# A change to a kernel

A Trainium2 kernel in raw Bass. Each change is traced through the code before it is run; then its result is given, and at the end why.

## The inputs

From the reference program:

~~~python
D_MODEL = 1024
BATCH = 1
SEQ = 256
DEPTH = 1
MEM_LEN = 256
EPS = 1e-6
LRU_WIDTH = 512
LRU_BLOCKS = 8
LRU_BLOCK = LRU_WIDTH // LRU_BLOCKS
CONV_WIDTH = 4
LRU_C = 8.0
MLA_HEADS = 8
QK_NOPE = 64
QK_ROPE = 32
QK_HEAD = QK_NOPE + QK_ROPE
V_DIM = 64
Q_LORA = 256
KV_LORA = 128
MLA_WIDTH = MLA_HEADS * V_DIM
ROPE_THETA = 10000.0
Q_BLOCK = 128
MIX_WIDTH = LRU_WIDTH + MLA_WIDTH
OFF_Y = LRU_WIDTH
OFF_CQ = 2 * LRU_WIDTH
OFF_CKV = OFF_CQ + Q_LORA
OFF_KR = OFF_CKV + KV_LORA
IN_COLS = OFF_KR + QK_ROPE
MEM_HEADS = 4
MEM_HEAD_DIM = 128
MEM_WIDTH = MEM_HEADS * MEM_HEAD_DIM
D_FF = 2816
FFN_CONV = 3
DEPTH_2 = 2
HEAD_DIM = 64
N_ATTN_HEADS = D_MODEL // HEAD_DIM
N_DIFF_HEADS = N_ATTN_HEADS // 4
DIL_GROUPS = ((128, 1), (512, 4), (2048, 16))
HEADS_PER_DIL = (N_ATTN_HEADS - N_DIFF_HEADS) // len(DIL_GROUPS)
N_DIL_HEADS = HEADS_PER_DIL * len(DIL_GROUPS)
DIL_WIDTH = N_DIL_HEADS * HEAD_DIM
DIFF_QK_DIM = HEAD_DIM // 2
DIFF_V_WIDTH = N_DIFF_HEADS * HEAD_DIM
def setup_inputs(seed=0):
    out = dict(first_inputs(seed))
    for name, value in second_inputs(seed + 1).items():
        if name != "x":
            out[name + "_2"] = value
    return out
def setup_inputs(seed=0):
    import zlib
    import numpy as np
    out = dict(_drawn_inputs(seed))
    spreads = {}
    factors = {'lru_b_a': 8.0,
     'lru_b_i': 8.0,
     'mem_attn_norm': 6.776,
     'mem_norm': 3.802,
     'mem_q_norm': 3.429,
     'mem_k_norm': 3.421,
     'ffn_conv_b': 3.707,
     'attn_norm_2': 2.848,
     'dil_q_gain_2': 8.0,
     'dil_k_gain_2': 8.0,
     'diff_q_gain_2': 8.0,
     'diff_k_gain_2': 5.434,
     'diff_lambda_q2_2': 6.539,
     'diff_lambda_k2_2': 2.824,
     'diff_out_gain_2': 24.886,
     'hgrn_norm_2': 33.785,
     'hgrn_out_gain_2': 109.476,
     'ffn_norm_2': 8.0,
     'moe_norm_2': 7.232}
    for name, (base, spread) in spreads.items():
        noise = np.random.default_rng([zlib.crc32(name.encode()), seed]).standard_normal(out[name].shape)
        drawn = base * np.exp(spread * noise) if base else spread * noise
        out[name] = __import__('jax').numpy.asarray(drawn.astype(out[name].dtype))
    for name, factor in factors.items():
        out[name] = (out[name] * factor).astype(out[name].dtype)
    return out
~~~

## The kernel

This version passes the check below. Parts that the changes do not touch are left out, as marked.

~~~python
import math
import numpy as np
import concourse.bass as bass
from concourse import mybir
F32 = mybir.dt.float32
I32 = mybir.dt.int32
U32 = mybir.dt.uint32
ALU = mybir.AluOpType
ACT = mybir.ActivationFunctionType
AX = mybir.AxisListType.X
P = 128
S = 256
WORK = 13312
TT = S // P
D = 1024
KD = D // P
EPS = 1e-6
HALF = 512
# ... lines 19 to 22 left out
LC = LRU_W // P
Q_LORA, KV_LORA, ROPE = 256, 128, 32
HEADS, NOPE, QK, VD = 8, 64, 96, 64
# ... lines 26 to 29 left out
DIL_HEADS = 12
DIFF_HEADS = 4
HG_HEADS, CHUNK = 8, 64
NE, FE = 8, 3584
ECH = FE // HALF
E_UNITS = 6 * ECH
LAM_INIT = 0.8 - 0.6 * math.exp(-0.3 * 0)
FAR = 1.0e32
def offsets(sizes):
    at, out = 0, {}
# ... lines 40 to 58 left out
UNITS_AT, N_FIXED = offsets([("w_in", 4), ("w_in_tail", 2), ("w_mem_kv", 4), ("w_uq", 1), ("w_ukv", 1), ("w_out", 4),
                             ("w_mem_q", 2), ("w_mem_o", 2), ("w_up", FT), ("w_down", FT // 2), ("attn_w_in", 12),
                             ("attn_w_out", 4), ("ffn_gate_up", FT), ("ffn_w_down", FT // 2), ("hgrn_w_in", 16),
                             ("hgrn_w_out", 4)])
# ... lines 63 to 66 left out
for _c in range(ECH + 1):
    if _c < ECH:
        EXPERT_ORDER += [("gate", _c, 0), ("gate", _c, 1), ("up", _c, 0), ("up", _c, 1)]
# ... lines 70 to 78 stand in the diff
    def sb(name, shape, dt=F32):
# ... lines 80 to 85 left out
    hTh = sb("hTh", [KD, S], F32R)
    hTl = sb("hTl", [KD, S], F32R)
    hP = nc.alloc_sbuf_tensor_at("hP", [P, KD, S], F32, offset=hT_at)
    xn = sb("xn", [TT, D])
# ... lines 90 to 97 left out
    work_r = nc.alloc_sbuf_tensor_at("work_r", [P, WORK], F32R, offset=work_at)
    work_b = nc.alloc_sbuf_tensor_at("work_b", [P, 2 * WORK], mybir.dt.bfloat16, offset=work_at)
    ps = nc.alloc_psum_tensor("ps", [P, 8, HALF], F32)
# ... lines 101 to 105 left out
    def area(at, *shape, of=None):
        n = int(np.prod(shape))
        assert at + n <= WORK
        v = (work if of is None else of)[:, at:at + n]
        if len(shape) == 2:
            v = v.rearrange("p (a b) -> p a b", a=shape[0])
        if len(shape) == 3:
            v = v.rearrange("p (a b c) -> p a b c", a=shape[0], b=shape[1])
        return v
    def const(name, n, at=0):
        return consts[:, CONST[name] + at:CONST[name] + at + n]
    def col(name, c, n=1):
        return cols[:, COLS[name] + c:COLS[name] + c + n]
    def row(name, n):
        return rows[:, ROWS[name]:ROWS[name] + n]
# ... lines 121 to 123 left out
    SHARED = {
        "oT_hi": dict(mla=4, mem=2, attn=4, hgrn=4), "hid_hi": dict(ffn=FT, ffn2=FT), "hid": dict(ffn=FT, ffn2=FT),
        "att_scores": (16, 8, 20), "att_max": (16, 8, 20), "att_probs": (16, 8, 20),
        "att_transposed": (16, 8, 16), "att_probsT": (16, 8, 16), "att_weighted": (16, 8, 16), "att_out": (16, 8, 16),
        "qkT_ps": dict(mla=8, mem=4, attn=8), "qkT": dict(mla=8, mem=8, attn=8),
        "oT_ps": dict(mla=2, mem=2, attn=4, hgrn=4), "oT": dict(mla=4, mem=2, attn=4, hgrn=4),
        "x_change": dict(mixer=7, memory=5, ffn=14, attn=7, ffn2=14, hgrn=7),
        "ms": dict(lru=1, latent=1, mem_k=1, mla_head=2, mla=1, mem_q=1, attn_head=4, diff=1, hgrn=2),
        "std": dict(lru=1, latent=1, mem_k=1, mla_head=2, mla=1, mem_q=1, attn_head=4, diff=1, hgrn=2),
        "gu": dict(ffn=FT, ffn2=FT), "gated_sigmoid": dict(ffn=FT, ffn2=FT), "gated_read": dict(ffn=FT, ffn2=FT),
    }
    place = {}
    for shared, parts in SHARED.items():
# ... lines 137 to 140 left out
    def sem(name):
        shared = place.get(name, (name, 0))[0]
        if shared not in sems:
            sems[shared] = nc.alloc_semaphore(shared)
        return sems[shared]
    def reached(name, value):
        return sem(name), value + place.get(name, (name, 0))[1]
# ... lines 148 to 181 left out
    aqk = [area(1024 * j, TT, HALF) for j in range(4)]
    av = [area(4096 + 512 * j, TT, 256) for j in range(4)]
# ... lines 184 to 195 stand in the diff
    kstT = hP[:, 0:4, :]
# ... lines 197 to 213 left out
    ssq, msum, std, rstd = tiny(16), tiny(16), tiny(16), tiny(16)
# ... lines 215 to 239 left out
    SCORE_BANK = (0, 1, 6)
    att = {}
    for s, at in ATT_AT.items():
        n = len(UNITS[s])
        att[s] = dict(s=[area(at + 256 * b, S) for b in range(3)], p=[area(at + 768 + 256 * b, S) for b in range(3)],
                      pT=[area(at + 1536 + 256 * b, S) for b in range(2)],
# ... lines 246 to 260 stand in the diff
    sp = {k: tiny(8) for k in ("a", "b", "c", "s", "s2", "p", "out")}
    lat = {k: tiny(4) for k in ("ssq", "ms", "std", "r")}
    osq = {k: tiny(2) for k in ("ssq", "ms", "std", "r")}
    heads_st = [sb(f"heads_st{i}", [64]) for i in range(3)]
# ... lines 265 to 269 left out
    attn_ms, attn_std = junk[:, 128:208], junk[:, 208:288]
# ... lines 271 to 282 left out
    def counted(ins, name, by=1):
# ... lines 284 to 286 left out
    def _(pe):
# ... lines 288 to 292 left out
        def split_product(out, terms, first=True, last=True, ready=None):
            for j, (sh, sl, mh, ml) in enumerate(terms):
                if ready is not None:
                    ready(j)
                nc.tensor.matmul(out, sh, mh, start=(first and j == 0), stop=False)
                nc.tensor.matmul(out, sh, ml, start=False, stop=False)
                ins = nc.tensor.matmul(out, sl, mh, start=False, stop=(last and j == len(terms) - 1))
            return ins
        def by_k(w, k, n):
            return [p[:, 0:k * n].rearrange("p (k n) -> p k n", k=k) for p in w]
        def accumulate(out, pairs, first=True, last=True):
# ... lines 304 to 372 left out
        def token_major(name, n0, srch, srcl, banks, width=HALF):
# ... lines 374 to 428 left out
        for t in range(TT):
            for h in range(2):
                ts, hs = slice(t * P, (t + 1) * P), slice(h * 384, (h + 1) * 384)
# ... lines 432 to 437 left out
        for t in range(TT):
            for h in range(2):
                ts, hs = slice(t * P, (t + 1) * P), slice(h * HALF, (h + 1) * HALF)
# ... lines 441 to 478 left out
        at_in, at_out = UNITS_AT["attn_w_in"], UNITS_AT["attn_w_out"]
# ... lines 480 to 501 stand in the diff
        def attn_turned(j):
            pe.wait_ge(*reached("attn_heads_normed", j + 1))
# ... lines 504 to 509 stand in the diff
                                                  aqk[j][:, t, 256 * i + c * P:256 * i + (c + 1) * P], ident)
                counted(ins, "attn_qkT_ps")
        def score(i):
            g, rs, c, _, _, _ = score_of(i)
            pe.wait_ge(*reached("attn_qkT", 2 * g + 2))
            if i > 0:
                pe.wait_ge(*reached("dil_att_read", i))
            nc.tensor.matmul(ps[:, S_BANK, 0:P], aqT[g][rs, c, 0:P], akT[g][rs, c, 0:P], start=True, stop=True)
# ... lines 518 to 529 stand in the diff
                ins = nc.tensor.transpose(ps[:, PT_BANK, b * P:(b + 1) * P], p[:, b * P:(b + 1) * P], ident)
            counted(ins, "dil_att_transposed")
        def weigh(j):
# ... lines 533 to 564 stand in the diff
            counted(ins, "attn_oT_ps")
        def attn_out(n, q):
# ... lines 567 to 575 stand in the diff
            if q == 3:
                release(at_out + n, "attn_x_change")
# ... lines 578 to 621 stand in the diff
                    lambda k: pe.wait_ge(*reached("ffn2_hid", k + 1)))
# ... lines 623 to 634 left out
        for half in range(2):
# ... lines 636 to 639 left out
            for h in range(4):
                for c in range(4):
                    q0 = 64 * (c % 2)
# ... lines 643 to 657 left out
            for c in range(4):
                q0, t = 64 * (c % 2), c // 2
# ... lines 660 to 693 left out
        before = const("before", P)
# ... lines 695 to 832 left out
    def _(act):
        A = nc.scalar.activation
        made = [0]
        def hi_to(m):
            for n in range(made[0], m):
                act.wait_ge(raw_loaded[n % RAW], 16 * (n // RAW + 1))
                if n >= SPLIT:
                    act.wait_ge(*released[n - SPLIT])
                A(wh[:, n % SPLIT, :], raw[:, n % RAW, :], ACT.Copy).then_inc(sem("hi_made"), 1)
            made[0] = max(made[0], m)
# ... lines 843 to 890 left out
        def oT_high(stage, groups, gain=1.0):
# ... lines 892 to 919 left out
        A(z, z, ACT.Sigmoid, scale=2.0 * math.sqrt(2.0 / math.pi)).then_inc(sem("gelu_sig"), 1)
# ... lines 921 to 988 left out
        for i in range(2):
            act.wait_ge(*reached("mla_head_ms", i + 1))
            A(heads_st[1][:, 16 * i:16 * i + 16], heads_st[0][:, 16 * i:16 * i + 16], ACT.Sqrt).then_inc(sem("mla_head_std"), 1)
        hi_to(UNITS_AT["w_ukv"] + 4)
        for g in range(8):
            act.wait_ge(*reached("mla_qkT_ps", g + 1))
            dst = (mqT if g < 4 else mkT)[0:QK, 2 * (g % 4):2 * (g % 4) + 2, :]
# ... lines 996 to 998 left out
        for t in range(TT):
# ... lines 1000 to 1004 left out
            A(junk[:, 0:HALF], mo[:, t, :], ACT.Square, accum_out=osq["ssq"][:, t:t + 1]).then_inc(sem("mla_ssq"), 1)
# ... lines 1006 to 1025 left out
        for f in range(FT + 2):
# ... lines 1027 to 1040 left out
            if f >= 2:
                j = f - 2
                act.wait_ge(*reached("ffn_product", j + 1))
                A(hidh[:, j, :], sg[j % 4], ACT.Copy).then_inc(sem("ffn_hid_hi"), 1)
        hi_to(UNITS_AT["attn_w_in"] + 2)
# ... lines 1046 to 1076 stand in the diff
              accum_out=dsum[:, n + 1:n + 2]).then_inc(sem("dil_att_probs"), 1)
        def turned(j):
            act.wait_ge(*reached("dil_att_transposed", j + 1))
# ... lines 1080 to 1140 stand in the diff
        for f in range(FT + 1):
# ... lines 1142 to 1145 left out
            if f >= 1:
                j = f - 1
                act.wait_ge(*reached("ffn2_gated_read", j + 1))
                A(hidh[:, j, :], sg[j % 4], ACT.Copy).then_inc(sem("ffn2_hid_hi"), 1)
        hi_to(UNITS_AT["hgrn_w_in"] + 2)
        A(rh[:], col("moe_w_router_2", 0, KD * NE), ACT.Copy).then_inc(sem("router_hi"), 1)
# ... lines 1152 to 1170 left out
        for g in range(24):
# ... lines 1172 to 1187 left out
            else:
                A(gv[:, g % 2, ((g - 20) // 2) * HALF:((g - 20) // 2 + 1) * HALF], ps[:, g % 8, :],
                  ACT.Copy).then_inc(sem("hgrn_in_read"), 1)
            if g % 2 == 1:
                hi_to(UNITS_AT["hgrn_w_in"] + (g // 2 if g < 16 else g - 8) + 4)
        for half in range(2):
# ... lines 1194 to 1205 left out
            for b in range(2):
                act.wait_ge(*reached("hgrn_o", 16 * (half + 1)))
                for t in range(TT):
                    dst = xn[:, t, (4 * half + 2 * b) * P:(4 * half + 2 * b + 2) * P].rearrange("p (a v) -> p a v", a=2)
# ... lines 1210 to 1273 left out
    def _(dve):
        V = nc.vector
        steps = [0]
        def step(ins):
            ins.then_inc(sem("vector_step"), 1)
            steps[0] += 1
            dve.wait_ge(*reached("vector_step", steps[0]))
# ... lines 1281 to 1283 left out
        def lo_to(m):
            for n in range(made[0], m):
                dve.wait_ge(sem("hi_made"), n + 1)
                V.tensor_tensor(wl[:, n % SPLIT, :], raw[:, n % RAW, :], wh[:, n % SPLIT, :].bitcast(F32),
                                ALU.subtract).then_inc(sem("lo_made"), 1)
            made[0] = max(made[0], m)
        def oT_low(stage, groups, gain=1.0):
# ... lines 1291 to 1348 left out
                        step(V.scalar_tensor_tensor(out=s, in0=u["dist"], scalar=-u["slope"], in1=src, op0=ALU.mult,
                                                    op1=ALU.add))
# ... lines 1351 to 1399 left out
        step(V.scalar_tensor_tensor(out=sp["p"], in0=sp["p"], scalar=1.0, in1=sp["s"], op0=ALU.add, op1=ALU.mult))
        step(V.tensor_scalar(sp["c"], sp["c"], 0.0, -8.0, ALU.max, ALU.mult))
        V.scalar_tensor_tensor(out=sp["out"], in0=sp["p"], scalar=-16.0, in1=sp["c"], op0=ALU.mult,
                               op1=ALU.add).then_inc(sem("softplus"), 1)
# ... lines 1404 to 1451 left out
        ins = V.reciprocal(ri[1][:, 2, :], ri[1][:, 0, :])
# ... lines 1453 to 1459 left out
        V.tensor_scalar(lat["ms"][:, 0:2], lat["ssq"][:, 0:2], 1.0 / Q_LORA, EPS, ALU.mult, ALU.add)
        step(V.tensor_scalar(lat["ms"][:, 2:4], lat["ssq"][:, 2:4], 1.0 / KV_LORA, EPS, ALU.mult, ALU.add))
# ... lines 1462 to 1486 left out
        turn = 2.0 * math.pi
# ... lines 1488 to 1546 left out
        V.tensor_scalar(osq["ms"], osq["ssq"], 1.0 / HALF, EPS, ALU.mult, ALU.add).then_inc(sem("mla_ms"), 1)
# ... lines 1548 to 1551 left out
        for c in range(LC):
            dve.wait_ge(*reached("mla_oT_hi", 2 * (c // 2) + 2))
            V.scalar_tensor_tensor(out=hTl[:, LC + c, :], in0=ps[:, c // 2, (c % 2) * S:(c % 2) * S + S],
                                   scalar=col("mla_out_norm", c), in1=hTh[:, LC + c, :].bitcast(F32), op0=ALU.mult,
                                   op1=ALU.subtract).then_inc(sem("mla_oT"), 1)
# ... lines 1557 to 1566 left out
        def low_hidden(stage, j):
            dve.wait_ge(*reached(stage + "_hid_hi", j + 1))
            V.tensor_tensor(hidl[:, j, :], sg[j % 4], hidh[:, j, :].bitcast(F32), ALU.subtract).then_inc(sem(stage + "_hid"), 1)
        norm("ffn_norm", UNITS_AT["w_up"] + 3)
        for f in range(FT + 2):
            if f < FT:
                dve.wait_ge(*reached("ffn_centre", f + 1))
                lo_to(UNITS_AT["w_up"] + f + 4)
                for tap in range(2):
                    for i in range(2):
                        w = col("ffn_conv_w", tap * 2 * 2 * FT + f + i * FT)
                        y, src = cv[f % 4][i], ps[:, f % 4, i * S:(i + 1) * S]
# ... lines 1579 to 1592 left out
        residual("ffn_x_change", 14, UNITS_AT["attn_w_in"])
# ... lines 1594 to 1607 stand in the diff
            V.tensor_scalar(m3[:, :, 0:n // 2], m3[:, :, 0:n // 2], 1.0, EPS * w, ALU.mult, ALU.add)
            V.tensor_scalar(m3[:, :, n // 2:n], m3[:, :, n // 2:n], 1.0 / w, EPS, ALU.mult,
                            ALU.add).then_inc(sem("attn_head_ms"), 1)
        def head_scale(j):
            w, n, ms, sd = head_parts(j)
            dve.wait_ge(*reached("attn_head_std", j + 1))
            step(V.reciprocal(ms, sd))
            heads = aqk[j].rearrange("p t (a b) -> p (t a) b", b=w)
            V.tensor_tensor(heads, heads, ms.unsqueeze(2).to_broadcast([P, TT * n, w]),
                            ALU.mult).then_inc(sem("attn_heads_normed"), 1)
        def biased(i):
            _, _, _, dist, slope, n = score_of(i)
            s = asc[i % 2]
            dve.wait_ge(*reached("dil_att_scores", i + 1))
            if i >= 2:
                dve.wait_ge(*reached("dil_att_probs", i - 1))
            V.scalar_tensor_tensor(out=s, in0=dist, scalar=-slope, in1=ps[:, S_BANK, 0:DIST_W], op0=ALU.mult,
                                   op1=ALU.add).then_inc(sem("dil_att_read"), 1)
# ... lines 1626 to 1646 stand in the diff
                p0, p1 = apr[2 * (h % 2)], apr[2 * (h % 2) + 1]
                V.scalar_tensor_tensor(out=p0[:, 0:P], in0=p1[:, 0:P], scalar=i4[:, 2:3], in1=p0[:, 0:P], op0=ALU.mult,
                                       op1=ALU.add)
                V.scalar_tensor_tensor(out=p0[:, P:], in0=p1[:, P:], scalar=i4[:, 3:4], in1=p0[:, P:], op0=ALU.mult,
# ... lines 1651 to 1666 stand in the diff
            al = alpha[:, 0].rearrange("p (g x) -> p g x", g=3)
# ... lines 1668 to 1670 left out
            V.tensor_tensor(al, a2[:, 0:1].to_broadcast([P, 3, 8]), nm, ALU.subtract).then_inc(sem("alpha_diff"), 1)
        def dilated_mixed():
            sm = dsum[:, 0:24].rearrange("p (g x) -> p g x", g=3)
# ... lines 1674 to 1748 stand in the diff
# ... lines 1749 to 1759 left out
        V.tensor_tensor(rl[:], col("moe_w_router_2", 0, KD * NE), rh[:].bitcast(F32), ALU.subtract).then_inc(sem("router_lo"), 1)
        V.tensor_tensor(lbs["d"], col("hgrn_lb_logits_2", 8, 8), col("hgrn_lb_logits_2", 0, 8),
                        ALU.subtract).then_inc(sem("lb_diff"), 1)
# ... lines 1763 to 1778 left out
        at = UNITS_AT["hgrn_w_in"]
# ... lines 1780 to 1787 left out
        def factors(half, step_):
            hs = slice(4 * half, 4 * half + 4)
            b16 = chunks(gB[:, hs, :])
            if step_ == 0:
                if half == 1:
                    dve.wait_ge(*reached("hgrn_factors", 4))
                V.tensor_tensor(chunks(gD[:]), b16, b16[:, :, CHUNK // 2:CHUNK // 2 + 1].to_broadcast([P, 16, CHUNK]),
                                ALU.subtract).then_inc(sem("hgrn_d1"), 1)
            if step_ == 1:
                dve.wait_ge(*reached("hgrn_eq", 4 * half + 1))
                V.tensor_tensor(gQ[:], gQ[:], gq[:, hs, :], ALU.mult).then_inc(sem("hgrn_factors"), 1)
                dve.wait_ge(*reached("hgrn_eq", 4 * half + 2))
                V.tensor_tensor(gK[:], gK[:], gk[:, hs, :], ALU.mult).then_inc(sem("hgrn_factors"), 1)
# ... lines 1801 to 1810 left out
        def out_norm(half, step_):
            o = xn[:, :, half * HALF:(half + 1) * HALF]
            heads = o.rearrange("p t (h v) -> p t h v", v=P)
            st = [h[:, 8 * half:8 * half + 8] for h in heads_st]
# ... lines 1815 to 1891 left out
        step(V.scalar_tensor_tensor(out=tmp, in0=tmp, scalar=1.0, in1=sel, op0=ALU.add, op1=ALU.mult))
# ... lines 1893 to 1980 left out
def constants():
    c = np.zeros((P, N_CONST), np.float32)
    def put(name, v):
        v = np.asarray(v, np.float32).reshape(P, -1)
        c[:, CONST[name]:CONST[name] + v.shape[1]] = v
# ... lines 1986 to 1994 left out
    dist = []
# ... lines 1996 to 2006 left out
def lay_out(a):
# ... lines 2008 to 2014 left out
        elif name in ("mla_q_norm", "mla_k_norm"):
# ... lines 2016 to 2025 left out
    def put(n, m):
        units[n, :, 0:m.shape[1]] = m
# ... lines 2028 to 2030 left out
    def by_halves(at, w, width=HALF):
# ... lines 2032 to 2034 left out
    def by_rows(at, w):
        for j in range(w.shape[0] // S):
            put(at + j, k_tiles(w[j * S:(j + 1) * S]))
    U = UNITS_AT
# ... lines 2039 to 2048 left out
    for name, gate, up in (("w_up", w_up[:, :D_FF], w_up[:, D_FF:]),
                           ("ffn_gate_up", f["ffn_w_gate_2"][0], f["ffn_w_up_2"][0])):
        for j in range(FT):
            cut = slice(P * j, P * (j + 1))
            put(U[name] + j, k_tiles(np.concatenate([gate[:, cut], up[:, cut]], axis=1)))
# ... lines 2054 to 2064 stand in the diff
    by_halves(U["hgrn_w_in"] + 12, f["hgrn_w_in_2"][0][:, 2 * D:3 * D])
    by_rows(U["hgrn_w_out"], f["hgrn_w_out_2"][0])
# ... lines 2067 to 2099 left out
~~~

## The check

Each version is built for the chip and then run in the instruction-level simulator with its race detector on. The run must end, and the outputs must be finite and agree with the reference within bounds. A version can fail by a data race, a semaphore race, a deadlock, NaN or inf, wrong values, a read of memory that it has not written, or a refusal by the build. The simulator fills memory that was never written with NaN and refuses most reads of bytes that still belong to an earlier tile.

## Change 1, to the kernel above

~~~diff
--- before.py
+++ after.py
@@ -70,9 +70,6 @@
     if _c > 0:
         EXPERT_ORDER += [("down", _c - 1, 0), ("down", _c - 1, 1)]
 UNIT_OF = {u: j for j, u in enumerate(EXPERT_ORDER)}
-ATTN_PIECES = (((0, 0), (0, 1), (1, 0), (1, 1), (2, 0)),
-               ((2, 1), (3, 0), (3, 1), (4, 0), (4, 1), (5, 1)),
-               ((5, 0), (6, 0), (6, 1), (7, 0), (7, 1)))
 DIL_SLOPES = [2.0 ** (-8.0 * (h + 1) / 16) for h in range(16)]
 NORMS = ["attn_norm", "mem_norm", "mem_attn_norm", "ffn_norm", "attn_norm_2", "ffn_norm_2", "hgrn_norm_2", "moe_norm_2"]
 def build(nc, units_d, consts_d, cols_d, rows_d, moe_gain_d, lru_w_d, x_d, mem_d, pos_d, out_d):
@@ -184,12 +181,15 @@
     aqT = [area(6144 + 1024 * j, 2, S) for j in range(4)]
     akT = [area(6656 + 1024 * j, 2, S) for j in range(4)]
     DIST_W = P + S
+    ATTN_STATS = ((48, 32), (0, 16), (16, 16), (32, 16))
     asc = [area(10240 + DIST_W * b, DIST_W) for b in range(2)]
     apr = [area(11008 + DIST_W * b, DIST_W) for b in range(4)]
     apT = [area(12544 + DIST_W * b, DIST_W) for b in range(2)]
-    asq = [area(9216, 1024), area(9216, 1024), area(9216, 1024), area(0, 1024)]
-    dsq = area(1024, 512)
+    asq = [area(9216, 1024), area(9216, 1024), area(9216, 1024), area(1024, 1024)]
+    dsq = area(9216, 512)
     S_BANK, PT_BANK, O_BANK, QT_BANKS = 4, 5, 6, (7, 3)
+    oTh = [area(0, 2, S, of=work_r)] + [hTh[:, 2 * g:2 * g + 2, :] for g in range(3)]
+    oTl = [area(512, 2, S, of=work_r)] + [hTl[:, 2 * g:2 * g + 2, :] for g in range(3)]
     gq, gk, gB = area(0, HG_HEADS, S), area(2048, HG_HEADS, S), area(4096, HG_HEADS, S)
     gv, gg = area(6144, TT, D), area(8192, TT, D)
     gD, gQ, gK = area(10240, 4, S), area(11264, 4, S), area(12288, 4, S)
@@ -246,15 +246,16 @@
                       nmax=tiny(n), sum=tiny(n), inv=tiny(n))
     dnmax, dsum, dinv = tiny(40), tiny(40), tiny(16)
     def score_of(i):
-        if i < DIL_HEADS:
-            g, hh = i // 4, i % 4
-            b = 64 * (hh % 2)
-            return g, slice(b, b + 64), hh // 2, const("dist", DIST_W, g * DIST_W), DIL_SLOPES[i], 2 * i
-        c = i - DIL_HEADS
-        b = 32 * (c % 4)
-        return 3, slice(b, b + 32), c // 4, const("dist", DIST_W, 3 * DIST_W), DIL_SLOPES[DIL_HEADS + c // 2], 24 + 2 * c
+        if i < 8:
+            b = 32 * (i % 4)
+            return 0, slice(b, b + 32), i // 4, const("dist", DIST_W, 3 * DIST_W), DIL_SLOPES[DIL_HEADS + i // 2], 24 + 2 * i
+        h = i - 8
+        g, hh = h // 4, h % 4
+        b = 64 * (hh % 2)
+        return g + 1, slice(b, b + 64), hh // 2, const("dist", DIST_W, g * DIST_W), DIL_SLOPES[h], 2 * h
     def value_of(j):
-        return (j // 4, j % 4, slice(64 * j, 64 * j + 64))
+        c = 64 * (j + DIL_HEADS if j < DIFF_HEADS else j - DIFF_HEADS)
+        return j // 4, j % 4, slice(c, c + 64)
     lam4 = tiny(8)
     warm = tiny(1)
     mla_gain = tiny(2)
@@ -480,22 +481,21 @@
         def attn_in(j, u, t):
             n = at_in + 3 * j + u
             hi, lo = unit(n)
-            o = 0
-            for k, part in ATTN_PIECES[u]:
-                width = (HALF, 256)[part]
-                out = (ps[:, t, :], ps[:, 2, 256 * t:256 * t + 256])[part]
+            width, ks = (256, range(KD)) if u == 2 else (HALF, range(4 * u, 4 * u + 4))
+            out = ps[:, 2, 256 * t:256 * t + 256] if u == 2 else ps[:, t, :]
+            if j > 0 and u == 0:
+                pe.wait_ge(*reached("attn_in_read", 3 * (j - 1) + 1 + t))
+            if j > 0 and u == 2 and t == 0:
+                pe.wait_ge(*reached("attn_in_read", 3 * j))
+            ts = slice(t * P, (t + 1) * P)
+            for i, k in enumerate(ks):
                 tile_ready(k)
-                if k == 0 and j > 0 and not (part == 1 and t == 1):
-                    pe.wait_ge(*reached("attn_in_read", 3 * (j - 1) + (3 if t == 1 else 1 + part)))
-                ts = slice(t * P, (t + 1) * P)
-                first, last = k == 0 and (part == 0 or t == 0), k == KD - 1
-                shared = part == 1
-                nc.tensor.matmul(out, hTh[:, k, ts], hi[:, o:o + width], start=first, stop=False, skip_group_check=shared)
-                nc.tensor.matmul(out, hTh[:, k, ts], lo[:, o:o + width], start=False, stop=False, skip_group_check=shared)
-                ins = nc.tensor.matmul(out, hTl[:, k, ts], hi[:, o:o + width], start=False, stop=last,
-                                       skip_group_check=shared)
-                o += width
-            if t == 1 or u == 2:
+                o = slice(width * i, width * (i + 1))
+                first, last = k == 0 and not (u == 2 and t == 1), k == KD - 1
+                nc.tensor.matmul(out, hTh[:, k, ts], hi[:, o], start=first, stop=False, skip_group_check=u == 2)
+                nc.tensor.matmul(out, hTh[:, k, ts], lo[:, o], start=False, stop=False, skip_group_check=u == 2)
+                ins = nc.tensor.matmul(out, hTl[:, k, ts], hi[:, o], start=False, stop=last, skip_group_check=u == 2)
+            if t == 1 or u == 1:
                 counted(ins, "attn_in")
             if t == 1:
                 release(n, "attn_in")
@@ -504,6 +504,8 @@
             for i in range(2):
                 if j > 0:
                     pe.wait_ge(*reached("attn_qkT", 2 * j - 1 + i))
+                if i == 0 and j == 3:
+                    pe.wait_ge(*reached("attn_oT", 1))
                 for c in range(2):
                     for t in range(TT):
                         ins = nc.tensor.transpose(ps[:, QT_BANKS[i], (2 * c + t) * P:(2 * c + t + 1) * P],
@@ -518,12 +520,12 @@
             counted(nc.tensor.matmul(ps[:, S_BANK, P:P + S], aqT[g][rs, c, P:S], akT[g][rs, c, :], start=True, stop=True),
                     "dil_att_scores")
         def turn(j):
-            if j < DIL_HEADS:
-                pe.wait_ge(*reached("dil_att_probs", j + 1))
+            if j < DIFF_HEADS:
+                pe.wait_ge(*reached("diff_combined", j + 1))
+                p = apr[2 * (j % 2)]
+            else:
+                pe.wait_ge(*reached("dil_att_probs", j + 5))
                 p = apr[j % 4]
-            else:
-                pe.wait_ge(*reached("diff_combined", j - DIL_HEADS + 1))
-                p = apr[2 * (j % 2)]
             if j > 0:
                 pe.wait_ge(*reached("dil_att_probsT", j))
             for b in range(3):
@@ -533,32 +535,34 @@
             g, h, _ = value_of(j)
             vs = slice(64 * h, 64 * h + 64)
             pT = apT[j % 2]
+            pe.wait_ge(*reached("attn_in_read", 3 * g + 3))
             pe.wait_ge(*reached("dil_att_probsT", j + 1))
             if j > 0:
                 pe.wait_ge(*reached("dil_att_out", j))
             accumulate(ps[:, O_BANK, 0:64], [(pT[:, 0:P], av[g][:, 0, vs])])
             counted(accumulate(ps[:, O_BANK, 64:P], [(pT[:, P:2 * P], av[g][:, 0, vs]), (pT[:, 2 * P:], av[g][:, 1, vs])]),
                     "dil_att_weighted")
+        def diff_tick(k):
+            if k < 8:
+                score(k)
+            if k >= 3 and k % 2 == 1:
+                turn((k - 3) // 2)
+            if k >= 4 and k % 2 == 0:
+                weigh((k - 4) // 2)
         def dil_tick(i):
             if i < DIL_HEADS:
-                score(i)
+                score(8 + i)
             if 0 <= i - 1 < DIL_HEADS:
-                turn(i - 1)
+                turn(DIFF_HEADS + i - 1)
             if 0 <= i - 2 < DIL_HEADS:
-                weigh(i - 2)
-        def diff_tick(k):
-            if k < 8:
-                score(DIL_HEADS + k)
-            if k >= 3 and k % 2 == 1:
-                turn(DIL_HEADS + (k - 3) // 2)
-            if k >= 4 and k % 2 == 0:
-                weigh(DIL_HEADS + (k - 4) // 2)
-        def attn_oT(g):
-            pe.wait_ge(*reached("attn_mixed", 1 if g < 3 else 2))
-            pe.wait_ge(*reached("attn_qkT", 8))
-            if g > 0:
-                pe.wait_ge(*reached("attn_oT", g))
-            for c in (2 * g, 2 * g + 1):
+                weigh(DIFF_HEADS + i - 2)
+        def attn_oT(n):
+            pe.wait_ge(*reached("attn_mixed", n + 1))
+            pe.wait_ge(*reached("attn_qkT", 6 if n == 0 else 8))
+            if n > 0:
+                pe.wait_ge(*reached("attn_oT", n))
+            c0 = (6, 0, 2, 4)[n]
+            for c in (c0, c0 + 1):
                 for t in range(TT):
                     ins = nc.tensor.transpose(ps[:, QT_BANKS[0], (c % 2) * S + t * P:(c % 2) * S + (t + 1) * P],
                                               xn[:, t, c * P:(c + 1) * P], ident)
@@ -567,9 +571,13 @@
             w = by_k(unit(at_out + n), 2, D)
             t, h = q // 2, q % 2
             ts, hs = slice(t * P, (t + 1) * P), slice(h * HALF, (h + 1) * HALF)
-            pe.wait_ge(*reached("attn_in_read", 12))
+            c0 = (6, 0, 2, 4)[n]
+            if n == 0 and q < 3:
+                pe.wait_ge(*reached("attn_in_read", 10 + q))
+            if n == 0 and q == 3:
+                pe.wait_ge(*reached("attn_qkT", 8))
             pe.wait_ge(*reached("attn_oT", n + 1))
-            ins = split_product(ps[:, q, :], [(hTh[:, 2 * n + k, ts], hTl[:, 2 * n + k, ts], w[0][:, k, hs], w[1][:, k, hs])
+            ins = split_product(ps[:, q, :], [(oTh[n][:, k, ts], oTl[n][:, k, ts], w[0][:, k, hs], w[1][:, k, hs])
                                               for k in range(2)], first=(n == 0), last=(n == 3))
             if n == 3 or q == 3:
                 counted(ins, "attn_x_change")
@@ -578,44 +586,62 @@
         for u in range(3):
             for t in range(TT):
                 attn_in(0, u, t)
-        for j in range(1, 4):
-            attn_in(j, 0, 0)
-            if j > 1:
-                dil_tick(4 * (j - 1) - 1)
-            attn_in(j, 0, 1)
-            attn_in(j, 1, 0)
-            attn_turned(j - 1)
-            attn_in(j, 1, 1)
-            dil_tick(4 * (j - 1))
-            attn_in(j, 2, 0)
-            dil_tick(4 * (j - 1) + 1)
-            attn_in(j, 2, 1)
-            dil_tick(4 * (j - 1) + 2)
-        for i in range(11, 14):
-            dil_tick(i)
+        attn_in(1, 0, 0)
+        attn_in(1, 0, 1)
+        attn_turned(0)
+        diff_tick(0)
+        attn_in(1, 1, 0)
+        diff_tick(1)
+        diff_tick(2)
+        attn_in(1, 1, 1)
+        diff_tick(3)
+        attn_in(1, 2, 0)
+        diff_tick(4)
+        diff_tick(5)
+        attn_in(1, 2, 1)
+        diff_tick(6)
+        attn_in(2, 0, 0)
+        diff_tick(7)
+        diff_tick(8)
+        attn_in(2, 0, 1)
+        diff_tick(9)
+        attn_turned(1)
+        attn_in(2, 1, 0)
+        diff_tick(10)
+        dil_tick(0)
+        attn_in(2, 1, 1)
+        dil_tick(1)
+        attn_in(2, 2, 0)
+        dil_tick(2)
+        attn_in(2, 2, 1)
+        dil_tick(3)
+        attn_in(3, 0, 0)
+        attn_oT(0)
+        attn_in(3, 0, 1)
+        attn_turned(2)
+        attn_in(3, 1, 0)
+        dil_tick(4)
+        attn_in(3, 1, 1)
+        dil_tick(5)
+        attn_in(3, 2, 0)
+        dil_tick(6)
+        attn_in(3, 2, 1)
+        dil_tick(7)
         attn_turned(3)
-        diff_tick(0)
-        diff_tick(1)
-        attn_oT(0)
         attn_out(0, 0)
-        for q in range(1, 4):
-            diff_tick(q + 1)
-            attn_out(0, q)
-        diff_tick(5)
-        attn_oT(1)
-        attn_out(1, 0)
-        for q in range(1, 4):
-            diff_tick(q + 5)
-            attn_out(1, q)
-        diff_tick(9)
-        attn_oT(2)
-        attn_out(2, 0)
-        diff_tick(10)
-        for q in range(1, 4):
-            attn_out(2, q)
-        attn_oT(3)
-        for q in range(4):
-            attn_out(3, q)
+        dil_tick(8)
+        attn_out(0, 1)
+        dil_tick(9)
+        attn_out(0, 2)
+        dil_tick(10)
+        attn_out(0, 3)
+        dil_tick(11)
+        dil_tick(12)
+        dil_tick(13)
+        for n in range(1, 4):
+            attn_oT(n)
+            for q in range(4):
+                attn_out(n, q)
         norm("ffn_norm_2")
         gated("ffn2", UNITS_AT["ffn_gate_up"])
         project_out("ffn2_x_change", UNITS_AT["ffn_w_down"], FT, hidh, hidl,
@@ -1046,31 +1072,27 @@
         norm("attn_norm_2", UNITS_AT["attn_w_in"] + 3)
         at = UNITS_AT["attn_w_in"]
         def attn_copied(j, part):
-            act.wait_ge(*reached("attn_in", 4 * j + (3 if part == 0 else 4)))
-            if part == 1:
+            act.wait_ge(*reached("attn_in", 4 * j + 2 + part))
+            if part == 2:
                 src, dst = ps[:, 2, :].rearrange("p (t c) -> p t c", t=TT), av[j]
             else:
-                src, dst = ps[:, part // 2, :], aqk[j][:, part // 2, :]
+                src, dst = ps[:, part, :], aqk[j][:, part, :]
             A(dst, src, ACT.Copy).then_inc(sem("attn_in_read"), 1)
         def attn_head_std(j):
-            o, n = 16 * j, (16, 16, 16, 32)[j]
+            o, n = ATTN_STATS[j]
             act.wait_ge(*reached("attn_head_ms", j + 1))
             A(attn_std[:, o:o + n], attn_ms[:, o:o + n], ACT.Sqrt).then_inc(sem("attn_head_std"), 1)
         def attn_turned(j):
             for i, m in enumerate((aqT, akT)):
                 act.wait_ge(*reached("attn_qkT_ps", 2 * j + i + 1))
-                gain = (("dil_q_gain_2", "dil_k_gain_2"), ("diff_q_gain_2", "diff_k_gain_2"))[j // 3][i]
+                gain = (("dil_q_gain_2", "dil_k_gain_2"), ("diff_q_gain_2", "diff_k_gain_2"))[j == 0][i]
                 A(m[j], ps[:, QT_BANKS[i], :].rearrange("p (a b) -> p a b", a=2), ACT.Identity,
                   scale=col(gain, 0)).then_inc(sem("attn_qkT"), 1)
         def exponentials(i):
             _, _, _, _, _, n = score_of(i)
             act.wait_ge(*reached("dil_att_max", i + 1))
-            if 4 <= i < DIL_HEADS:
-                act.wait_ge(*reached("dil_att_transposed", i - 3))
-            if i >= DIL_HEADS + 4:
-                act.wait_ge(*reached("dil_att_transposed", DIL_HEADS + (i - DIL_HEADS - 4) // 2 + 1))
-            elif i >= DIL_HEADS:
-                act.wait_ge(*reached("dil_att_transposed", DIL_HEADS))
+            if i >= 4:
+                act.wait_ge(*reached("dil_att_transposed", (i - 4) // 2 + 1 if i < 8 else max(4, i - 7)))
             p, s = apr[i % 4], asc[i % 2]
             A(p[:, 0:P], s[:, 0:P], ACT.Exp, bias=dnmax[:, n:n + 1], accum_out=dsum[:, n:n + 1])
             A(p[:, P:], s[:, P:], ACT.Exp, bias=dnmax[:, n + 1:n + 2],
@@ -1080,61 +1102,81 @@
             if j >= 2:
                 act.wait_ge(*reached("dil_att_weighted", j - 1))
             A(apT[j % 2][:], ps[:, PT_BANK, 0:DIST_W], ACT.Copy).then_inc(sem("dil_att_probsT"), 1)
+        def diff_tick(k):
+            if k >= 3 and k % 2 == 1:
+                turned((k - 3) // 2)
+            if k < 8:
+                exponentials(k)
         def dil_tick(i):
             if 0 <= i - 1 < DIL_HEADS:
-                turned(i - 1)
+                turned(DIFF_HEADS + i - 1)
             if i < DIL_HEADS:
-                exponentials(i)
-        def diff_tick(k):
-            if k >= 3 and k % 2 == 1:
-                turned(DIL_HEADS + (k - 3) // 2)
-            if k < 8:
-                exponentials(DIL_HEADS + k)
-        def attn_oT_high(g):
-            act.wait_ge(*reached("attn_oT_ps", g + 1))
-            A(hTh[:, 2 * g:2 * g + 2, :], ps[:, QT_BANKS[0], :].rearrange("p (a b) -> p a b", a=2),
-              ACT.Copy).then_inc(sem("attn_oT_hi"), 1)
+                exponentials(8 + i)
+        def attn_oT_high(n):
+            act.wait_ge(*reached("attn_oT_ps", n + 1))
+            A(oTh[n], ps[:, QT_BANKS[0], :].rearrange("p (a b) -> p a b", a=2), ACT.Copy).then_inc(sem("attn_oT_hi"), 1)
+        hi_to(at + 4)
+        attn_copied(0, 0)
+        attn_copied(0, 1)
         hi_to(at + 5)
-        for part in range(3):
-            attn_copied(0, part)
-        hi_to(at + 6)
+        attn_copied(0, 2)
         attn_head_std(0)
         act.wait_ge(*reached("lam_dots", 2))
         A(lam4[:, 2:4], lam4[:, 0:2], ACT.Exp).then_inc(sem("lam_exps"), 1)
-        for j in range(1, 4):
-            if j > 1:
-                dil_tick(4 * (j - 1) - 1)
-            hi_to(at + 3 * j + 4)
-            attn_turned(j - 1)
-            dil_tick(4 * (j - 1))
-            hi_to(at + 3 * j + 5)
-            attn_copied(j, 0)
-            dil_tick(4 * (j - 1) + 1)
-            attn_copied(j, 1)
-            attn_copied(j, 2)
-            hi_to(at + 3 * j + 6)
-            dil_tick(4 * (j - 1) + 2)
-            if j < 3:
-                attn_head_std(j)
-        dil_tick(11)
+        hi_to(at + 6)
+        attn_turned(0)
+        diff_tick(0)
+        hi_to(at + 7)
+        diff_tick(1)
+        diff_tick(2)
+        attn_copied(1, 0)
+        attn_copied(1, 1)
+        diff_tick(3)
+        hi_to(at + 8)
+        diff_tick(4)
+        diff_tick(5)
+        attn_copied(1, 2)
+        attn_head_std(1)
+        diff_tick(6)
+        hi_to(at + 9)
+        diff_tick(7)
+        diff_tick(8)
+        diff_tick(9)
+        attn_turned(1)
+        dil_tick(0)
+        hi_to(at + 10)
+        attn_copied(2, 0)
+        attn_copied(2, 1)
+        dil_tick(1)
+        dil_tick(2)
+        hi_to(at + 11)
+        act.wait_ge(*reached("diff_ms", 1))
+        A(heads_st[1][:, 48:56], heads_st[0][:, 48:56], ACT.Sqrt).then_inc(sem("diff_std"), 1)
+        attn_copied(2, 2)
+        attn_head_std(2)
+        dil_tick(3)
+        attn_oT_high(0)
+        hi_to(at + 12)
+        attn_turned(2)
+        dil_tick(4)
+        attn_copied(3, 0)
+        attn_copied(3, 1)
+        hi_to(at + 13)
+        dil_tick(5)
         attn_head_std(3)
-        dil_tick(12)
+        dil_tick(6)
+        attn_copied(3, 2)
+        hi_to(at + 14)
+        dil_tick(7)
+        attn_turned(3)
+        for i in range(8, 13):
+            dil_tick(i)
         act.wait_ge(*reached("alpha_diff", 1))
         A(alpha[:, 0], alpha[:, 0], ACT.Exp).then_inc(sem("alpha_exp"), 1)
-        attn_turned(3)
-        diff_tick(0)
-        diff_tick(1)
-        attn_oT_high(0)
-        for k in range(2, 6):
-            diff_tick(k)
-        hi_to(UNITS_AT["attn_w_out"] + 4)
+        hi_to(at + 15)
         attn_oT_high(1)
-        for k in range(6, 10):
-            diff_tick(k)
-        hi_to(UNITS_AT["ffn_gate_up"] + 1)
+        hi_to(at + 16)
         attn_oT_high(2)
-        act.wait_ge(*reached("diff_ms", 1))
-        A(heads_st[1][:, 48:56], heads_st[0][:, 48:56], ACT.Sqrt).then_inc(sem("diff_std"), 1)
         attn_oT_high(3)
         hi_to(UNITS_AT["ffn_gate_up"] + 2)
         norm("ffn_norm_2", UNITS_AT["ffn_gate_up"] + 3)
@@ -1594,14 +1636,13 @@
         norm("attn_norm_2", UNITS_AT["attn_w_in"] + 3)
         at = UNITS_AT["attn_w_in"]
         def head_parts(j):
-            w = 64 if j < 3 else 32
-            n = HALF // w
-            ms, sd = [b[:, 16 * j:16 * j + TT * n] for b in (attn_ms, attn_std)]
-            return w, n, ms, sd
+            w = 64 if j > 0 else 32
+            o, n = ATTN_STATS[j]
+            return w, HALF // w, attn_ms[:, o:o + n], attn_std[:, o:o + n]
         def head_squares(j):
             w, n, ms, _ = head_parts(j)
             flat = aqk[j].rearrange("p t c -> p (t c)")
-            dve.wait_ge(*reached("attn_in_read", 3 * j + 3))
+            dve.wait_ge(*reached("attn_in_read", 3 * j + 2))
             step(V.tensor_tensor(asq[j], flat, flat, ALU.mult))
             step(V.tensor_reduce(ms, asq[j].rearrange("p (a b) -> p a b", b=w), AX, ALU.add))
             m3 = ms.rearrange("p (t a) -> p t a", t=TT)
@@ -1626,21 +1667,14 @@
             dve.wait_ge(*reached("dil_att_read", i + 1))
             V.reduce_max(dnmax[:, n:n + 1], s[:, 0:P], AX, negate=True)
             V.reduce_max(dnmax[:, n + 1:n + 2], s[:, P:], AX, negate=True).then_inc(sem("dil_att_max"), 1)
-        def dil_tick(i):
-            if i < DIL_HEADS:
-                biased(i)
-            if 0 <= i - 2 < DIL_HEADS:
-                _, _, cs = value_of(i - 2)
-                dve.wait_ge(*reached("dil_att_weighted", i - 1))
-                V.tensor_copy(xn[:, :, cs], ps[:, O_BANK, 0:P].rearrange("p (t c) -> p t c", t=TT)).then_inc(sem("dil_att_out"), 1)
         def diff_tick(k):
             if k < 8:
-                biased(DIL_HEADS + k)
+                biased(k)
             if k >= 2 and k % 2 == 0 and k < 10:
                 h = (k - 2) // 2
                 n = 24 + 4 * h
                 i4 = dinv[:, 4 * h:4 * h + 4]
-                dve.wait_ge(*reached("dil_att_probs", DIL_HEADS + 2 * h + 2))
+                dve.wait_ge(*reached("dil_att_probs", 2 * h + 2))
                 step(V.reciprocal(i4, dsum[:, n:n + 4]))
                 step(V.scalar_tensor_tensor(out=i4[:, 2:4], in0=i4[:, 2:4], scalar=lam4[:, 4:5], in1=dsum[:, n:n + 2],
                                             op0=ALU.mult, op1=ALU.mult))
@@ -1651,16 +1685,42 @@
                                        op1=ALU.add).then_inc(sem("diff_combined"), 1)
             if k >= 4 and k % 2 == 0:
                 h = (k - 4) // 2
-                _, _, cs = value_of(DIL_HEADS + h)
-                dve.wait_ge(*reached("dil_att_weighted", DIL_HEADS + h + 1))
+                _, _, cs = value_of(h)
+                dve.wait_ge(*reached("dil_att_weighted", h + 1))
                 for t in range(TT):
                     ins = V.tensor_scalar(xn[:, t, cs], ps[:, O_BANK, 64 * t:64 * t + 64], dinv[:, 4 * h + t:4 * h + t + 1],
                                           None, ALU.mult)
                 ins.then_inc(sem("dil_att_out"), 1)
-        def attn_oT_low(g):
-            dve.wait_ge(*reached("attn_oT_hi", g + 1))
-            V.tensor_tensor(hTl[:, 2 * g:2 * g + 2, :], ps[:, QT_BANKS[0], :].rearrange("p (a b) -> p a b", a=2),
-                            hTh[:, 2 * g:2 * g + 2, :].bitcast(F32), ALU.subtract).then_inc(sem("attn_oT"), 1)
+        def dil_tick(i):
+            if i < DIL_HEADS:
+                biased(8 + i)
+            if 0 <= i - 2 < DIL_HEADS:
+                j = DIFF_HEADS + i - 2
+                _, _, cs = value_of(j)
+                dve.wait_ge(*reached("dil_att_weighted", j + 1))
+                V.tensor_copy(xn[:, :, cs], ps[:, O_BANK, 0:P].rearrange("p (t c) -> p t c", t=TT)).then_inc(sem("dil_att_out"), 1)
+        def diff_normed():
+            fo = xn[:, :, 768:1024]
+            dve.wait_ge(*reached("dil_att_out", DIFF_HEADS))
+            step(V.tensor_tensor(dsq.rearrange("p (a b) -> p a b", a=TT), fo, fo, ALU.mult))
+            st = [h[:, 48:56] for h in heads_st]
+            step(V.tensor_reduce(st[0], dsq.rearrange("p (a b) -> p a b", a=8), AX, ALU.add))
+            k2 = (1.0 - LAM_INIT) ** 2
+            V.tensor_scalar(st[0], st[0], 1.0 / (64 * k2), EPS / k2, ALU.mult, ALU.add).then_inc(sem("diff_ms"), 1)
+        def diff_scaled():
+            fo = xn[:, :, 768:1024]
+            st = [h[:, 48:56] for h in heads_st]
+            dve.wait_ge(*reached("diff_std", 1))
+            step(V.reciprocal(st[2], st[1]))
+            for t in range(TT):
+                o = fo[:, t, :].rearrange("p (h v) -> p h v", v=64)
+                step(V.tensor_tensor(o, o, st[2][:, 4 * t:4 * t + 4].unsqueeze(2).to_broadcast([P, 4, 64]), ALU.mult))
+                ins = V.tensor_tensor(o, o, row("diff_out_gain_2", 64).unsqueeze(1).to_broadcast([P, 4, 64]), ALU.mult)
+            ins.then_inc(sem("attn_mixed"), 1)
+        def attn_oT_low(n):
+            dve.wait_ge(*reached("attn_oT_hi", n + 1))
+            V.tensor_tensor(oTl[n], ps[:, QT_BANKS[0], :].rearrange("p (a b) -> p a b", a=2),
+                            oTh[n].bitcast(F32), ALU.subtract).then_inc(sem("attn_oT"), 1)
         def dilated_weights():
             settle()
             nm = dnmax[:, 0:24].rearrange("p (g x) -> p g x", g=3)
@@ -1674,75 +1734,76 @@
             al = alpha[:, 0].rearrange("p (g x) -> p g x", g=3)
             a2 = alpha[:, 1].rearrange("p (g x) -> p g x", g=3)
             dve.wait_ge(*reached("alpha_exp", 1))
-            dve.wait_ge(*reached("dil_att_out", DIL_HEADS))
             step(V.tensor_tensor(a2, al, sm, ALU.mult))
             step(V.tensor_tensor(a2[:, 0], a2[:, 0], a2[:, 1], ALU.add))
             step(V.tensor_tensor(a2[:, 0], a2[:, 0], a2[:, 2], ALU.add))
             step(V.reciprocal(a2[:, 0], a2[:, 0]))
             step(V.tensor_tensor(al, al, a2[:, 0:1].to_broadcast([P, 3, 8]), ALU.mult))
             af = alpha[:, 0].rearrange("p (h t) -> p t h", t=TT)
-            for t in range(TT):
-                o = xn[:, t, 0:768].rearrange("p (h v) -> p h v", v=64)
-                ins = V.tensor_tensor(o, o, af[:, t, :].unsqueeze(2).to_broadcast([P, 12, 64]), ALU.mult)
-            ins.then_inc(sem("attn_mixed"), 1)
+            for g in range(3):
+                dve.wait_ge(*reached("dil_att_out", DIFF_HEADS + 4 * g + 4))
+                for t in range(TT):
+                    o = xn[:, t, 256 * g:256 * g + 256].rearrange("p (h v) -> p h v", v=64)
+                    ins = V.tensor_tensor(o, o, af[:, t, 4 * g:4 * g + 4].unsqueeze(2).to_broadcast([P, 4, 64]), ALU.mult)
+                ins.then_inc(sem("attn_mixed"), 1)
         dve.wait_ge(*reached("late_params", 32))
         for i in range(2):
             step(V.tensor_tensor(junk[:, 0:32], row(f"diff_lambda_q{i + 1}_2", 32), row(f"diff_lambda_k{i + 1}_2", 32), ALU.mult))
             V.tensor_reduce(lam4[:, i:i + 1], junk[:, 0:32], AX, ALU.add).then_inc(sem("lam_dots"), 1)
             dve.wait_ge(*reached("lam_dots", i + 1))
+        lo_to(at + 4)
+        head_squares(0)
         lo_to(at + 5)
-        head_squares(0)
-        lo_to(at + 6)
         head_scale(0)
         dve.wait_ge(*reached("lam_exps", 1))
         step(V.tensor_tensor(lam4[:, 4:5], lam4[:, 3:4], lam4[:, 2:3], ALU.subtract))
         step(V.tensor_scalar(lam4[:, 4:5], lam4[:, 4:5], LAM_INIT, None, ALU.subtract))
-        for j in range(1, 4):
-            if j > 1:
-                dil_tick(4 * (j - 1) - 1)
-            lo_to(at + 3 * j + 4)
-            dil_tick(4 * (j - 1))
-            lo_to(at + 3 * j + 5)
-            dil_tick(4 * (j - 1) + 1)
-            dil_tick(4 * (j - 1) + 2)
-            if j < 3:
-                head_squares(j)
-                lo_to(at + 3 * j + 6)
-                head_scale(j)
-        dil_tick(11)
+        lo_to(at + 6)
+        diff_tick(0)
+        lo_to(at + 7)
+        diff_tick(1)
+        diff_tick(2)
+        diff_tick(3)
+        head_squares(1)
+        lo_to(at + 8)
+        diff_tick(4)
+        diff_tick(5)
+        head_scale(1)
+        diff_tick(6)
+        lo_to(at + 9)
+        diff_tick(7)
+        diff_tick(8)
+        diff_tick(9)
+        diff_tick(10)
+        dil_tick(0)
+        lo_to(at + 10)
+        diff_normed()
+        dil_tick(1)
+        head_squares(2)
+        dil_tick(2)
+        lo_to(at + 11)
+        diff_scaled()
+        head_scale(2)
+        dil_tick(3)
+        attn_oT_low(0)
+        lo_to(at + 12)
+        dil_tick(4)
         head_squares(3)
-        lo_to(at + 15)
+        lo_to(at + 13)
+        dil_tick(5)
+        head_scale(3)
+        dil_tick(6)
+        lo_to(at + 14)
+        for i in range(7, 12):
+            dil_tick(i)
         dilated_weights()
         dil_tick(12)
-        head_scale(3)
         dil_tick(13)
         dilated_mixed()
-        diff_tick(0)
-        diff_tick(1)
-        attn_oT_low(0)
-        for k in range(2, 6):
-            diff_tick(k)
-        lo_to(UNITS_AT["attn_w_out"] + 4)
+        lo_to(at + 15)
         attn_oT_low(1)
-        for k in range(6, 10):
-            diff_tick(k)
+        lo_to(at + 16)
         attn_oT_low(2)
-        diff_tick(10)
-        fo = xn[:, :, 768:1024]
-        sqv = dsq.rearrange("p (a b) -> p a b", a=TT)
-        dve.wait_ge(*reached("dil_att_out", 16))
-        step(V.tensor_tensor(sqv, fo, fo, ALU.mult))
-        st = [h[:, 48:56] for h in heads_st]
-        step(V.tensor_reduce(st[0], dsq.rearrange("p (a b) -> p a b", a=8), AX, ALU.add))
-        k2 = (1.0 - LAM_INIT) ** 2
-        V.tensor_scalar(st[0], st[0], 1.0 / (64 * k2), EPS / k2, ALU.mult, ALU.add).then_inc(sem("diff_ms"), 1)
-        dve.wait_ge(*reached("diff_std", 1))
-        step(V.reciprocal(st[2], st[1]))
-        for t in range(TT):
-            o = fo[:, t, :].rearrange("p (h v) -> p h v", v=64)
-            step(V.tensor_tensor(o, o, st[2][:, 4 * t:4 * t + 4].unsqueeze(2).to_broadcast([P, 4, 64]), ALU.mult))
-            ins = V.tensor_tensor(o, o, row("diff_out_gain_2", 64).unsqueeze(1).to_broadcast([P, 4, 64]), ALU.mult)
-        ins.then_inc(sem("attn_mixed"), 1)
         attn_oT_low(3)
         residual("attn_x_change", 7, UNITS_AT["ffn_gate_up"], 0)
         norm("ffn_norm_2", UNITS_AT["ffn_gate_up"] + 3)
@@ -2054,11 +2115,12 @@
     by_rows(U["w_down"], f["w_down"][0])
     w_attn = f["attn_w_in_2"][0].reshape(KD, P, -1)
     for j in range(4):
-        q0, k0, v0 = (256 * j, 768 + 256 * j, 1536 + 256 * j) if j < 3 else (2304, 2560, 2816)
-        part = (np.concatenate([w_attn[:, :, q0:q0 + 256], w_attn[:, :, k0:k0 + 256]], axis=2), w_attn[:, :, v0:v0 + 256])
-        for u, pieces in enumerate(ATTN_PIECES):
-            put(U["attn_w_in"] + 3 * j + u, np.concatenate([part[i][k] for k, i in pieces], axis=1))
-    by_rows(U["attn_w_out"], f["attn_w_out_2"][0])
+        q0, k0, v0 = (256 * j - 256, 512 + 256 * j, 1280 + 256 * j) if j > 0 else (2304, 2560, 2816)
+        qk = np.concatenate([w_attn[:, :, q0:q0 + 256], w_attn[:, :, k0:k0 + 256]], axis=2)
+        for u in range(2):
+            put(U["attn_w_in"] + 3 * j + u, np.concatenate([qk[k] for k in range(4 * u, 4 * u + 4)], axis=1))
+        put(U["attn_w_in"] + 3 * j + 2, np.concatenate([w_attn[k, :, v0:v0 + 256] for k in range(KD)], axis=1))
+    by_rows(U["attn_w_out"], np.roll(f["attn_w_out_2"][0], S, axis=0))
     by_rows(U["ffn_w_down"], f["ffn_w_down_2"][0])
     by_columns(U["hgrn_w_in"], f["hgrn_w_in_2"][0][:, 0:2 * D])
     by_halves(U["hgrn_w_in"] + 8, f["hgrn_w_in_2"][0][:, 3 * D:])
~~~

### Trace

Step 1. Hunks in order.
- `ATTN_PIECES` is removed.
- Areas: `asq[3]` moves to words 1024..2048, `dsq` to 9216..9728, and `oTh[0]`/`oTl[0]` are new at words 0..1024. `ATTN_STATS` is added.
- `score_of`/`value_of`: the differential heads come first (i 0..7, group 0), the dilated ones second (i 8..19, groups 1..3).
- PE `attn_in`: units are now QK k 0..3, QK k 4..7, and V. Its waits on `attn_in_read` and its `attn_in` counts change.
- PE `attn_turned`: a wait on `attn_oT` 1 is added for j == 3.
- PE `turn`, `weigh`, ticks, `attn_oT`, `attn_out`: indices and waits change.
- PE schedule is rewritten.
- ACT: `attn_copied`, stats, gains, `exponentials`, ticks and schedule change.
- DVE: `head_parts`, ticks, `diff_normed`, `diff_scaled`, `dilated_mixed` and schedule change.
- Host layout: `attn_w_in` is repacked and `attn_w_out` rolled by 256 rows.

Step 2. Areas. `aqk[j]` is at 1024j, `av` at 4096..6144, `aqT[3]`/`akT[3]` at 9216..10240, `asc` from 10240, `apr` from 11008, `apT` from 12544 to 13312. `asq[0..2]` and `dsq` lie on `aqT[3]`/`akT[3]`. Does ACT's `attn_turned(3)` overwrite them while they are in use? It waits on `attn_qkT_ps` 7, which PE gives after `attn_heads_normed` 4. DVE gives that in `head_scale(3)`, after every `step` that read those squares. `asq[3]` lies on `aqk[1]`: DVE reaches `head_squares(3)` after `biased(12)`, which waited for score 13. That score follows the transposes of `attn_turned(1)` on PE, and PE matmuls complete in program order. Both overlaps are ordered.

Step 3. `attn_in` counts. `if t == 1 or u == 1` gives (0,1)=1, (1,0)=2, (1,1)=3, (2,1)=4 for each j. `attn_copied` waits for `4 * j + 2 + part`: part 0 waits for 2 (bank 0 complete), part 1 for 3 (bank 1), part 2 for 4 (bank 2). For j=2 the values are 10, 11, 12. The counts match.
Refill of banks: j=1, u=0, t=0 waits on read 1; t=1 waits on read 2; u=2 waits on read 3. All are correct.
In bank 2 only t=0 has `start`. It clears the whole bank's bits, so the t=1 columns overwrite first and then add, as the Trainium skill's PSUM page describes.

Step 4. Host layout against `attn_in`. Units 0 and 1 hold four k-slices 512 wide (2048 columns), and unit 2 holds eight slices 256 wide (2048). The slice `width * i` agrees. j=1 gives q0=0, k0=768, v0=1536; j=3 gives 512, 1280, 2048. The roll by S=256 puts the last 256 rows of `attn_w_out` first, matching `c0 = (6, 0, 2, 4)[n]`. The values line up.

Step 5. Differential stage, first trips. PE `diff_tick(3)` runs `turn(0)`, waiting on `diff_combined` 1. DVE gives it in `diff_tick(2)` after `dil_att_probs` 2. ACT gives that in `diff_tick(1)`.
`exponentials(4)` rewrites `apr[0]` after `dil_att_transposed` 1, and `turn(0)` read `apr[0]`. i=6 waits for 2. i=8 waits for max(4,1)=4, and i=12 waits for 5, where `turn(4)` read `apr[0]`. All hold.

Step 6. Does the middle of the schedule keep moving? ACT `attn_copied(1, 1)` needs `attn_in` 7, from PE `attn_in(1, 1, 1)`, which PE issues after `diff_tick(2)`. Score 2 there needs only read 2. DVE `head_squares(1)` waits on `attn_in_read` 5, which ACT has then given.
PE `attn_turned(1)` needs `attn_heads_normed` 2. DVE gives it after `attn_head_std` 2, which ACT issues after `attn_copied(1, 2)`. DVE `diff_normed` needs `dil_att_out` 4, from `diff_tick(10)`. ACT then gives `diff_std`, `attn_copied(2, 2)` and `attn_head_std(2)`. DVE `diff_scaled` gives `attn_mixed` 1 and `head_scale(2)` gives `attn_heads_normed` 3. Progress reaches PE `dil_tick(3)` as far as the printed lines show. The values of `RAW` and `SPLIT` are left out.

Step 7. PE continues `attn_in(3, 0, 0)`, `attn_oT(0)`, `attn_in(3, 0, 1)`, `attn_turned(2)`. `attn_oT` holds `pe.wait_ge(*reached("attn_qkT", 6 if n == 0 else 8))`. Who has brought `attn_qkT` to 6 by that point? Only ACT's `attn_turned(j)` increments it for this stage, twice per j: 2 after j=0, 4 after j=1, 6 after j=2. So the wait at n=0 needs both activations of ACT `attn_turned(2)`.

Step 8. ACT `attn_turned(2)` first waits on `reached("attn_qkT_ps", 2 * 2 + 0 + 1)`, that is 5. PE counts `attn_qkT_ps` 5 inside its own `attn_turned(2)`, which stands after `attn_oT(0)` in the PE program. A wait blocks its queue, so PE cannot reach `attn_turned(2)` while it sits in `attn_oT(0)`. `attn_qkT` stays at 4 for ever.

Step 9. Could the shared semaphore supply the difference? `"qkT": dict(mla=8, mem=8, attn=8)` makes one physical semaphore, and `reached` adds the offset of the attn part. The mla and mem increments precede this stage, and offsets are meant to absorb exactly those. The code computing `place` is left out, but the same offset scheme makes `score` wait for `2 * g + 2`, so the scale is the stage's own count. No other engine increments `attn_qkT` in the changed stage.

Step 10. ACT's order closes the loop a second time: it issues `attn_oT_high(0)`, waiting on `attn_oT_ps` 1, before `attn_turned(2)`. PE gives `attn_oT_ps` 1 only after the blocked wait. So PE waits for ACT's `attn_turned(2)`, and ACT waits for PE's `attn_oT(0)`. DVE stops as well, at `attn_oT_low(0)`, on `attn_oT_hi` 1.

Step 11. A related place: `attn_oT(0)` fills bank 7, and `attn_turned(2)` rewrites bank 7 with only `attn_qkT` 3 and `attn_heads_normed` 3 before it. The guard on `attn_oT` 1 sits at j == 3. DVE gives `attn_heads_normed` 3 before `attn_oT_low(0)`, so nothing would keep `attn_turned(2)` from overwriting what `attn_oT_low(0)` reads. It is a possible race, but PE never gets past the earlier wait, so it is not met.

Step 12. Remaining places. `attn_out(0, q)` waits on reads 10, 11, 12 for banks 0..2 and `attn_qkT` 8 for bank 3, each matching its last reader. `oTh[1..3]` use `hTh[0:6]`, written after all `attn_in` products. `dilated_mixed` gives three `attn_mixed` after one from `diff_scaled`, four in all, matching n+1.

Step 13. Weighing. The wait in `attn_oT(0)` for `attn_qkT` 6 cannot be met on any schedule, because its producer depends on later PE instructions. The bank 7 hazard lies beyond it, and nothing earlier was found to fail. The forecast is that the run stops with PE, ACT and DVE waiting on each other.

Verdict before the run: it deadlocks (chance of passing: 3 in 100).

### Result

The version deadlocked.

~~~text
DeadlockException: Deadlock detected!
simulate(): machine quiescent with 15 timeline(s) still parked — deadlock:
  Core 0: DVE waits for ACT, ACT waits for DVE.
  The program has branches, so an instruction said to be still to come may never run.
  Core 0: DVE is stuck at I-10892 (Reciprocal, kernel.py:1714): std (Sem208) is 9 and must be >= 12. ACT I-8533 (Activation, kernel.py:1154) would a
~~~

## Trying a fix

DVE stops in diff_scaled's reciprocal (line 1714): std is 9, needs 12. Places in SHARED run lru 0, latent 1, mem_k 2, mla_head 3, mla 5, mem_q 6, attn_head 7, diff 11. Two attn_head_std make 9; diff_std 1 means 12. ACT's line is cut; line 1154 is the diff Sqrt. Its diff_ms 1 also means 12, but ms holds 7 + 3 head_squares + diff_normed = 11. The change moved diff between heads 1 and 2. The five increments must be counted as they occur, heads 1, 2, diff 3, heads 4, 5; the total is unchanged and no semaphore is added. Behind it, steps 7 and 8's attn_qkT 6 needs 4, and step 11's bank 7 guard belongs at j == 2.

~~~diff
--- before.py
+++ after.py
@@ -505,5 +505,5 @@
                 if j > 0:
                     pe.wait_ge(*reached("attn_qkT", 2 * j - 1 + i))
-                if i == 0 and j == 3:
+                if i == 0 and j == 2:
                     pe.wait_ge(*reached("attn_oT", 1))
                 for c in range(2):
@@ -559,5 +559,5 @@
         def attn_oT(n):
             pe.wait_ge(*reached("attn_mixed", n + 1))
-            pe.wait_ge(*reached("attn_qkT", 6 if n == 0 else 8))
+            pe.wait_ge(*reached("attn_qkT", 4 if n == 0 else 8))
             if n > 0:
                 pe.wait_ge(*reached("attn_oT", n))
@@ -1081,5 +1081,5 @@
         def attn_head_std(j):
             o, n = ATTN_STATS[j]
-            act.wait_ge(*reached("attn_head_ms", j + 1))
+            act.wait_ge(*reached("attn_head_ms", j + 1 + j // 2))
             A(attn_std[:, o:o + n], attn_ms[:, o:o + n], ACT.Sqrt).then_inc(sem("attn_head_std"), 1)
         def attn_turned(j):
@@ -1151,5 +1151,5 @@
         dil_tick(2)
         hi_to(at + 11)
-        act.wait_ge(*reached("diff_ms", 1))
+        act.wait_ge(*reached("attn_head_ms", 3))
         A(heads_st[1][:, 48:56], heads_st[0][:, 48:56], ACT.Sqrt).then_inc(sem("diff_std"), 1)
         attn_copied(2, 2)
@@ -1652,5 +1652,5 @@
         def head_scale(j):
             w, n, ms, sd = head_parts(j)
-            dve.wait_ge(*reached("attn_head_std", j + 1))
+            dve.wait_ge(*reached("attn_head_std", j + 1 + j // 2))
             step(V.reciprocal(ms, sd))
             heads = aqk[j].rearrange("p t (a b) -> p (t a) b", b=w)
@@ -1711,5 +1711,5 @@
             fo = xn[:, :, 768:1024]
             st = [h[:, 48:56] for h in heads_st]
-            dve.wait_ge(*reached("diff_std", 1))
+            dve.wait_ge(*reached("attn_head_std", 3))
             step(V.reciprocal(st[2], st[1]))
             for t in range(TT):
~~~

ACT waits for ms 10 and DVE for std 10 around the differential norm; later heads use 11 and 12, and hgrn keeps its place. Each semaphore's increments come from one engine in order. PE attn_oT(0) needs only attn_turned(1), and attn_turned(2) then waits until ACT and DVE have read bank 7. DVE reaches attn_oT_low(0) without attn_turned(2). The left-out unit buffers, or a later overlap, remain the main risk. Chance of passing: 85 in 100.

The patched version passed the check.

The pass confirms the six edits together; on a chip the patched version was not run. No run tried the `attn_qkT` or bank 7 edit alone. The patch cures the fault and keeps the new order; `attn_turned(2)` gives up refilling bank 7 before `attn_oT` 1. "needs only attn_turned(1)" leaves out `attn_mixed` 1. "come from one engine" rests partly on left-out lines.

## Why change 1 failed

`reached` turns a stage's count into a total by adding the counts of the parts listed before it. That holds only while the stages increment in the listed order. The old kernel ran `diff_ms` after `head_squares(3)` and `diff_std` after `attn_head_std(3)`, so the counts agreed.

Behind it stood a second rule: a wait must not ask for a count whose producer needs a later instruction of the waiting queue. A chip would be harmed: the Trainium skill's hang page names an unsatisfiable set of semaphore waits as a cause of hangs.

The trace in hindsight. The outcome was reached by a wrong cause: the `attn_qkT` loop of steps 7 to 10. It is a second deadlock by the code (not run alone); PE's earlier wait for `attn_mixed` 1 already cannot be met. The patched version has 4 there.

Step 6: "ACT then gives `diff_std`" is false: ACT is held at its wait for `diff_ms` 1. So `attn_copied(2, 2)`, `attn_head_std(2)`, `attn_mixed` 1 and `attn_heads_normed` 3, which step 6 goes on to count, never come. "needs only read 2" omits `attn_qkT` 2.

Step 10: "DVE stops as well, at `attn_oT_low(0)`" is false: it stops in `diff_scaled`. "ACT waits for PE's `attn_oT(0)`" is false too: ACT stops before `attn_oT_high(0)`. So is "PE waits for ACT's `attn_turned(2)`": PE's wait for `attn_mixed` 1 comes first in `attn_oT(0)`.

Step 13: "nothing earlier was found to fail" rests on step 6. Its forecast puts PE in the loop, but the report names only DVE and ACT as waiting on each other.

Step 9 leaned on the left-out `place` code; the reported 12 fits the offset scheme. Step 11's bank 7 hazard is not in the patched version, whose guard is at j == 2.

To carry over. When a change reorders stages that share one counting semaphore through fixed offsets, recount the semaphore in the new program order at each wait, for every shared name.
